# A change to a kernel

A Trainium2 kernel in Tile. Each change is traced through the code before it is run; then its result is given, and at the end why.

## The inputs

From the reference program:

~~~python
D_MODEL = 1024
BATCH = 1
SEQ = 1024
DEPTH = 1
N_HEADS = 8
N_KV_HEADS = 2
HEAD_DIM = 64
Q_WIDTH = N_HEADS * HEAD_DIM
KV_WIDTH = N_KV_HEADS * HEAD_DIM
ROPE_THETA = 500000.0
ROT_FRACTION = 4
IDX_HEADS = 8
IDX_DIM = 64
IDXQ_WIDTH = IDX_HEADS * IDX_DIM
TOPK_MAX = 256
Q_BLOCK = 128
CONV_DIM = 512
CONV_WIDTH = 3
N_BRANCHES = 2
IN_SPLIT_SIZES = (Q_WIDTH, KV_WIDTH, KV_WIDTH, IDXQ_WIDTH, IDX_DIM, IDX_HEADS,
                  CONV_DIM, CONV_DIM, CONV_DIM, N_BRANCHES * D_MODEL)
IN_WIDTH = Q_WIDTH + 2 * KV_WIDTH + IDXQ_WIDTH + IDX_DIM + IDX_HEADS + 3 * CONV_DIM + N_BRANCHES * D_MODEL
N_GROUPS = 4
EXPERTS_PER_GROUP = 8
N_EXPERTS = N_GROUPS * EXPERTS_PER_GROUP
EXPERT_TOPK = 2
D_EXPERT = 512
EXPERT_BLOCK = 128
LN_EPS = 1e-5
DEEPNORM_ALPHA = (2 * DEPTH) ** 0.25
DEEPNORM_BETA = (8 * DEPTH) ** -0.25
kernel_name = "hybrid_dsa_shortconv_hmoe_block"
_drawn_inputs = setup_inputs
def setup_inputs(seed: int = 0) -> dict:
    key = jax.random.key(seed)
    ks = jax.random.split(key, 20)
    nrm = jax.random.normal
    L = DEPTH
    v_lo = Q_WIDTH + KV_WIDTH
    v_hi = v_lo + KV_WIDTH
    w_in = nrm(ks[1], (L, D_MODEL, IN_WIDTH), jnp.float32) * D_MODEL ** -0.5
    w_in = w_in.at[:, :, v_lo:v_hi].multiply(DEEPNORM_BETA)
    return {
        "x": nrm(ks[0], (BATCH, SEQ, D_MODEL), jnp.float32),
        "w_in": w_in,
        "gate_bias": 0.01 * nrm(ks[2], (L, N_BRANCHES * D_MODEL), jnp.float32),
        "w_attn_up": nrm(ks[3], (L, Q_WIDTH, D_MODEL), jnp.float32) * Q_WIDTH ** -0.5 * DEEPNORM_BETA,
        "w_conv_up": nrm(ks[4], (L, CONV_DIM, D_MODEL), jnp.float32) * CONV_DIM ** -0.5 * DEEPNORM_BETA,
        "conv_w": nrm(ks[5], (L, CONV_WIDTH, CONV_DIM), jnp.float32) * CONV_WIDTH ** -0.5,
        "w_out": nrm(ks[6], (L, D_MODEL, D_MODEL), jnp.float32) * D_MODEL ** -0.5 * DEEPNORM_BETA,
        "ln1_g": 1.0 + 0.02 * nrm(ks[7], (L, D_MODEL), jnp.float32),
        "ln1_b": 0.02 * nrm(ks[8], (L, D_MODEL), jnp.float32),
        "router_group_w": nrm(ks[9], (L, D_MODEL, N_GROUPS), jnp.float32) * D_MODEL ** -0.5,
        "router_group_b": 0.01 * nrm(ks[10], (L, N_GROUPS), jnp.float32),
        "router_expert_w": nrm(ks[11], (L, N_GROUPS, D_MODEL, EXPERTS_PER_GROUP), jnp.float32) * D_MODEL ** -0.5,
        "router_expert_b": 0.01 * nrm(ks[12], (L, N_GROUPS, EXPERTS_PER_GROUP), jnp.float32),
        "w_gate_e": nrm(ks[13], (L, N_EXPERTS, D_MODEL, D_EXPERT), jnp.float32) * D_MODEL ** -0.5,
        "w_up_e": nrm(ks[14], (L, N_EXPERTS, D_MODEL, D_EXPERT), jnp.float32) * D_MODEL ** -0.5,
        "w_down_e": nrm(ks[15], (L, N_EXPERTS, D_EXPERT, D_MODEL), jnp.float32) * D_EXPERT ** -0.5 * DEEPNORM_BETA,
        "ln2_g": 1.0 + 0.02 * nrm(ks[16], (L, D_MODEL), jnp.float32),
        "ln2_b": 0.02 * nrm(ks[17], (L, D_MODEL), jnp.float32),
    }
def setup_inputs(seed=0):
    import zlib
    import numpy as np
    out = dict(_drawn_inputs(seed))
    spreads = {}
    factors = {'gate_bias': 41.528,
     'w_attn_up': 3.267,
     'router_group_b': 8.0,
     'router_expert_b': 21.19,
     'ln2_g': 8.152,
     'ln2_b': 8.206}
    for name, (base, spread) in spreads.items():
        noise = np.random.default_rng([zlib.crc32(name.encode()), seed]).standard_normal(out[name].shape)
        drawn = base * np.exp(spread * noise) if base else spread * noise
        out[name] = __import__('jax').numpy.asarray(drawn.astype(out[name].dtype))
    for name, factor in factors.items():
        out[name] = (out[name] * factor).astype(out[name].dtype)
    return out
~~~

## The kernel

This version passes the check below. Parts that the changes do not touch are left out, as marked.

~~~python
import math
from contextlib import ExitStack, contextmanager
import numpy as np
import concourse.bass as bass
import concourse.tile as tile
from concourse import mybir
F32 = mybir.dt.float32
F32R = mybir.dt.float32r
I16 = mybir.dt.int16
U16 = mybir.dt.uint16
I32 = mybir.dt.int32
AF = mybir.ActivationFunctionType
OP = mybir.AluOpType
AX = mybir.AxisListType
P = 128
S = 1024
D = 1024
KT = D // P
NB = S // P
NH = 8
HD = 64
NE = 32
DE = 512
TOPK = 256
LN_EPS = 1e-5
ALPHA = 2.0 ** 0.25
NEG = -1.0e30
NOVF = 15
QUOTA = {"w": 5, "c": 8, "a": 3, "g": 3}
LATE = 20000
AHEAD = 2
BATCH = 6
SPARE = (4, 5, 10, 15, 20, 25)
SPAGES = 8
PREFETCH = 5
FINE = 10
NT = 3
LAST = 4
DVE_NORM = (7,)
POOL_NORM = ()
FAST = ()
FINISH = {8: (5, 7), 9: (6,), 10: ()}
HIPAGES = 16
MINFILL = 400.
MINFILL0 = 800.
FILLEND = 32
ET = mybir.EngineType
class PageList:
    def __init__(self, pages):
        self.pages = pages
    def __getitem__(self, key):
        return self.pages[key[1] // 2][:, key[1] % 2]
def build(tc, I, out):
    nc = tc.nc
    es = ExitStack()
    PSUM = bass.MemoryType.PSUM
    const = es.enter_context(tc.tile_pool(name="const", bufs=1))
    dram = es.enter_context(tc.tile_pool(name="dram", bufs=1, space=bass.MemoryType.DRAM))
    ot_d = dram.tile([P, 4, S], F32, name="ot_d")
    qn_d = dram.tile([S, 512], F32, name="qn_d")
    ga_d = dram.tile([8, P, S], F32, name="ga_d")
    gc_d = dram.tile([8, P, S], F32, name="gc_d")
    h1_d = dram.tile([S, D], F32, name="h1_d")
    y_d = dram.tile([S, D], F32, name="y_d")
    def iota(shape, pattern, base, mult, name, pool=None):
        t = (pool or const).tile(shape, F32, name=name)
        nc.gpsimd.iota(t, pattern=pattern, base=base, channel_multiplier=mult,
                       allow_small_or_imprecise_dtypes=True)
        return t
    diff = iota([P, P], [[1, P]], 0, -1, "diff")
    ident = const.tile([P, P], F32, name="ident")
    nc.vector.tensor_scalar(ident, diff, 0.0, None, op0=OP.is_equal)
    bias01 = const.tile([P, 2 * P], F32, name="bias01")
    nc.vector.memset(bias01, 0.0)
    nc.vector.tensor_scalar(bias01[:, P:], diff, 0.0, NEG, op0=OP.is_gt, op1=OP.mult)
    cosb = const.tile([P, NB, 16], F32, name="cosb")
    nc.sync.dma_start(cosb, I["rope"][0])
    sinb = const.tile([P, NB, 16], F32, name="sinb")
    nc.sync.dma_start(sinb, I["rope"][1])
    gbias = const.tile([P, 16], F32, name="gbias")
    nc.sync.dma_start(gbias, I["gate_bias"])
    cw = const.tile([P, 4, 3], F32, name="cw")
    nc.sync.dma_start(cw, I["conv_w"])
    wis = const.tile([P, NB, 8], F32, name="wis")
    big = es.enter_context(tc.tile_pool(name="big", bufs=4))
    d1 = ExitStack()
    pg = d1.enter_context(tc.tile_pool(name="pg", bufs=1))
    def page(name, shape=(P, 1024), dt=F32, tag="w"):
        return pg.tile(list(shape), dt, name=name, tag=tag, bufs=QUOTA[tag])
    def prio(offset):
        @contextmanager
        def g():
            tc.cur_priority += offset
            yield
            tc.cur_priority -= offset
        return g()
    def chunk(name, shape, dt=F32R):
        return big.tile(list(shape), dt, name=name, tag="er")
    def part(name, shape, tag, bufs, dt=F32, pool=None):
        return (pool or kv).tile(list(shape), dt, name=name, tag=tag, bufs=bufs)
    def split(src, hi, lo, hi_eng="act", lo_eng="dve"):
        if hi_eng == "act":
            nc.scalar.activation(hi, src, AF.Copy)
        else:
            nc.vector.tensor_copy(hi, src)
        eng = nc.vector if lo_eng == "dve" else nc.gpsimd
        eng.tensor_tensor(lo, src, hi.bitcast(F32), op=OP.subtract)
    def load_split(src, r, h, l, lo_eng="dve"):
        nc.sync.dma_start(r, src)
        split(r, h, l, lo_eng=lo_eng)
    def mm3(ps, sh, sl, mh, ml, start, stop):
        nc.tensor.matmul(ps, sh, mh, start=start, stop=False)
        nc.tensor.matmul(ps, sh, ml, start=False, stop=False)
        nc.tensor.matmul(ps, sl, mh, start=False, stop=stop)
    dp = ExitStack()
    ps = dp.enter_context(tc.tile_pool(name="ps", bufs=2, space=PSUM))
    def psf(name, shape=(P, 512), tag="f"):
        return ps.tile(list(shape), F32, name=name, tag=tag, bufs={"f": 2, "l": 3, "tr": 2, "pv": 1}[tag])
    d0 = ExitStack()
    kv = d0.enter_context(tc.tile_pool(name="kv", bufs=1))
    def load_pair(name, i, cols, tag, w, rtag="w"):
        r = page("wr", [P, 2, cols], tag=rtag)
        h = page("wh", [P, 2, cols], F32R, tag)
        l = page("wl", [P, 2, cols], F32R, tag)
        load_split(I[name][:, 2 * i:2 * i + 2], r, h, l)
        w[0].extend((h[:, 0], h[:, 1]))
        w[1].extend((l[:, 0], l[:, 1]))
    xh, xl = [], []
    wa = [], []
    for i in range(KT):
        if i % 2 == 0:
            load_pair("w_a", i // 2, 328, "c", wa, "a")
        if i % 2 == 0:
            xs = chunk("xs", [P, 2, 2, S])
        h, l = xs[:, i % 2, 0], xs[:, i % 2, 1]
        load_split(I["xt"][:, i], page("xr"), h, l)
        xh.append(h)
        xl.append(l)
    kT = kv.tile([P, 3, S], F32R, name="kT")
    kiT = [page("kiT", dt=F32R, tag="g") for _ in range(2)]
    vhl = kv.tile([P, NB, 2, P], F32R, name="vhl")
    def load_nat(name, cols, tags):
        w = [], []
        for i in range(4):
            load_pair(name, i, cols, tags[i], w, "wg"[i % 2])
        return w
    def proj_nat(w, cols, t):
        p = psf("pj")
        for k in range(KT):
            mm3(p[:, :cols], xh[k][:, t * P:(t + 1) * P], xl[k][:, t * P:(t + 1) * P], w[0][k], w[1][k],
                k == 0, k == KT - 1)
        return p
    def rope(n, t, heads):
        c = cosb[:, t, :][:, None, :].to_broadcast([P, heads, 16])
        s0 = sinb[:, t, 0:8][:, None, :].to_broadcast([P, heads, 8])
        s1 = sinb[:, t, 8:16][:, None, :].to_broadcast([P, heads, 8])
        a = kv.tile([P, 8, 16], F32, name="ropea", tag="ropea", bufs=1)
        b = kv.tile([P, 8, 16], F32, name="ropeb", tag="ropeb", bufs=1)
        a, b = a[:, :heads], b[:, :heads]
        nc.gpsimd.tensor_tensor(b[:, :, 0:8], n[:, :, 8:16], s0, op=OP.mult)
        nc.gpsimd.tensor_tensor(b[:, :, 8:16], n[:, :, 0:8], s1, op=OP.mult)
        nc.gpsimd.tensor_tensor(a, n[:, :, 0:16], c, op=OP.mult)
        nc.gpsimd.tensor_tensor(n[:, :, 0:16], a, b, op=OP.add)
    def stack(n, flip=0):
        st = page("st", [P, NH, 2, HD], F32R, "a")
        n3 = n.rearrange("p (h d) -> p h d", h=NH)
        for a, h0, h1 in ((0, 0, NH - flip), (1, NH - flip, NH)):
            if h1 > h0:
                nc.vector.tensor_copy(st[:, h0:h1, a], n3[:, h0:h1])
                nc.gpsimd.tensor_tensor(st[:, h0:h1, 1 - a], n3[:, h0:h1], st[:, h0:h1, a].bitcast(F32),
                                        op=OP.subtract)
        return st
    def stack_T(st, qT, half):
        tr = psf("tr", (P, 4, P), "tr")
        for h in range(4):
            nc.tensor.transpose(tr[:, h], st[:, 4 * half + h].rearrange("p a d -> p (a d)").bitcast(F32), ident)
        nc.scalar.activation(qT[:, 4 * half:4 * half + 4], tr, AF.Copy)
    first = [psf("pj", tag="f" if t < 2 else "l") for t in range(5)]
    for k in range(KT):
        for t, p in enumerate(first):
            mm3(p[:, :328], xh[k][:, t * P:(t + 1) * P], xl[k][:, t * P:(t + 1) * P], wa[0][k], wa[1][k],
                k == 0, k == KT - 1)
    for t in range(NB):
        p = first[t] if t < 5 else proj_nat(wa, 328, t)
        kn = part("kn", [P, 3, HD], "u", 2)
        nc.scalar.activation(kn, p[:, 0:192].rearrange("p (h d) -> p h d", h=3), AF.Copy)
        pv_ = p[:, 192:320].rearrange("p (g d) -> p g d", g=2)
# ... lines 188 to 209 left out
    for t in range(2, NB):
        p = proj_nat(w, 512, t)
        qn = part("qn", [P, 512], "u", 2)
        nc.scalar.activation(qn, p, AF.Copy)
        rope(qn.rearrange("p (h d) -> p h d", h=NH), t, NH)
# ... lines 215 to 218 left out
        L = (t + 1) * P
        sc = kv.tile([P, L], F32, name=f"score{t}")
        score[t] = sc
        for h in range(NH):
            for n0 in range(0, L, 512):
                n1 = min(L, n0 + 512)
                a = psf("sc", tag="l")[:, :n1 - n0]
                nc.tensor.matmul(a, qT[:, h], kiT[0][:, n0:n1], start=True, stop=False)
                nc.tensor.matmul(a, qT[0:HD, h], kiT[1][0:HD, n0:n1], start=False, stop=True)
                rl = part("rl", [P, 512], "ah", 2)[:, :n1 - n0]
                nc.scalar.activation(rl, a, AF.Relu)
                if h == 0:
                    nc.vector.tensor_scalar(sc[:, n0:n1], rl, wis[:, t, 0:1], 0.0, op0=OP.mult, op1=OP.add)
                else:
                    nc.vector.scalar_tensor_tensor(sc[:, n0:n1], rl, wis[:, t, h:h + 1], sc[:, n0:n1],
                                                   op0=OP.mult, op1=OP.add)
        nc.vector.tensor_tensor(sc[:, L - P:L], sc[:, L - P:L], bias01[:, P:], op=OP.add)
    w = load_nat("w_q", 512, "cccc")
    for t in range(NB):
        p = proj_nat(w, 512, t)
        qn = part("qn", [P, 512], "u", 2)
        nc.scalar.activation(qn, p, AF.Copy)
        rope(qn.rearrange("p (h d) -> p h d", h=NH), t, NH)
        nc.sync.dma_start(qn_d[t * P:(t + 1) * P, :], qn)
    junk = kv.tile([P, S], U16, name="junk")
    keys = kv.tile([P, 18 * P], U16, name="keys")
    def topk(blocks):
        ng = len(blocks)
        V = nc.vector
        def tmp(name, dt=F32):
            return const.tile([P, ng], dt, name=f"{name}{blocks[0]}")
        cnt, acc, neg, sg, off, need = [tmp(n) for n in ("cnt", "acc", "neg", "sg", "off", "need")]
        hi, lo, msk = [tmp(n, I32) for n in ("thi", "tlo", "msk")]
        L = [(t + 1) * P for t in blocks]
        key = [keys[:, sum(L[:i]):sum(L[:i + 1])] for i in range(ng)]
        def count(op, dt, c, o):
            for i in range(ng):
                V.tensor_scalar(junk[:, :L[i]], key[i].bitcast(dt), c[:, i:i + 1], None, op0=op, op1=OP.add,
                                accum_out=o[:, i:i + 1])
        def descend(name, base, dt, above=None):
            c = tmp(name)
            V.memset(c, base + 32768.0)
            for bit in range(15, -1, -1):
                count(OP.is_ge, dt, c, cnt)
                if above is not None:
                    V.tensor_tensor(cnt, cnt, above, op=OP.add)
                step = float(1 << bit)
                V.tensor_scalar(acc, cnt, TOPK - 0.5, step, op0=OP.is_ge, op1=OP.mult)
                V.scalar_tensor_tensor(c, acc, -step / 2 if bit else -1.0, c, op0=OP.add, op1=OP.add)
            return c
        for i, t in enumerate(blocks):
            h = score[t].bitcast(I16)[:, 1::2]
            m = junk[:, :L[i]].bitcast(I16)
# ... lines 272 to 274 left out
        above = tmp("above")
# ... lines 276 to 278 left out
        V.tensor_scalar(off, neg, 65535.0, None, op0=OP.mult)
        for i, t in enumerate(blocks):
            low = score[t].bitcast(U16)[:, 0::2]
            V.tensor_scalar(junk[:, :L[i]], low, sg[:, i:i + 1], off[:, i:i + 1], op0=OP.mult, op1=OP.add)
# ... lines 283 to 288 left out
        V.tensor_scalar(hi, hi, 16, None, op0=OP.logical_shift_left)
        V.tensor_tensor(tl, tl, sg, op=OP.mult)
        V.tensor_tensor(lo, tl, off, op=OP.add)
        V.tensor_tensor(hi, hi, lo, op=OP.bitwise_or)
        for i, t in enumerate(blocks):
            s = score[t]
            T = hi.bitcast(F32)[:, i:i + 1]
            jk, cm = junk[:, :L[i]], key[i]
            V.tensor_scalar(jk, s, T, None, op0=OP.is_gt, op1=OP.add, accum_out=cnt[:, i:i + 1])
            V.tensor_scalar(jk, s, T, None, op0=OP.is_equal)
            V.tensor_scalar(need[:, i:i + 1], cnt[:, i:i + 1], -1.0, float(TOPK), op0=OP.mult, op1=OP.add)
            V.tensor_tensor_scan(cm, jk, jk, 0.0, op0=OP.add, op1=OP.bypass)
            V.scalar_tensor_tensor(cm, cm, need[:, i:i + 1], jk, op0=OP.is_le, op1=OP.mult)
            V.scalar_tensor_tensor(s, s, T, cm, op0=OP.is_gt, op1=OP.add)
            nc.scalar.activation(s, s, AF.Copy, bias=NEG, scale=-NEG)
    def load_col(j, rtag="a"):
        r = page("cr", [P, KT, P], tag=rtag)
        h = page("ch", [P, KT, P], F32R)
        l = page("cl", [P, KT, P], F32R)
        load_split(I["w_ct"][j], r, h, l, "pool")
        return h, l
    def proj_col(j, use):
        h, l = load_col(j)
        for n in range(2):
            c = slice(n * 512, n * 512 + 512)
            p = psf("pc")
            for k in range(KT):
                mm3(p, h[:, k], l[:, k], xh[k][:, c], xl[k][:, c], k == 0, k == KT - 1)
            use(p, c)
    def load_up(name, j):
        w = page("uw", [P, 2, 4, P], F32R)
        load_split(I[name][j], part("ur", [P, 4, P], "u", 2), w[:, 0], w[:, 1], "pool")
        return w
    convh, convl = [], []
    conv_y = {}
    def conv_in(i):
        cc = page("cc", tag="g")
        proj_col(3 * i, lambda p, c: nc.scalar.activation(cc[:, c], p, AF.Copy))
        proj_col(3 * i + 1, lambda p, c: nc.vector.tensor_tensor(cc[:, c], p, cc[:, c], op=OP.mult))
        y = page("y", tag="g")
        nc.vector.tensor_scalar(y, cc, cw[:, i, 2:3], None, op0=OP.mult)
        nc.vector.scalar_tensor_tensor(y[:, 1:], cc[:, :S - 1], cw[:, i, 1:2], y[:, 1:], op0=OP.mult, op1=OP.add)
        nc.vector.scalar_tensor_tensor(y[:, 2:], cc[:, :S - 2], cw[:, i, 0:1], y[:, 2:], op0=OP.mult, op1=OP.add)
        conv_y[i] = y
    def conv_out(i):
        y = conv_y[i]
        h = page("convh", dt=F32R, tag="c")
        l = page("convl", dt=F32R, tag="c")
        def gated(p, c):
            nc.vector.tensor_tensor(y[:, c], p, y[:, c], op=OP.mult)
            split(y[:, c], h[:, c], l[:, c], lo_eng="pool")
        proj_col(3 * i + 2, gated)
        convh.append(h)
        convl.append(l)
    def up_half(uw, xh, xl, n, p):
        for k in range(4):
            mm3(p, uw[:, 0, k], uw[:, 1, k], xh(k), xl(k), k == 0, k == 3)
            yield
    def gconv_tile(j):
        uw = load_up("w_cu", j)
        g = page("g", tag="g")
        proj_col(12 + j, lambda p, c: nc.scalar.activation(g[:, c], p, AF.Sigmoid, bias=gbias[:, 8 + j:9 + j],
                                                           scale=1.0))
        for n in range(2):
            c = slice(n * 512, n * 512 + 512)
            p = psf("pu")
            for _ in up_half(uw, lambda k: convh[k][:, c], lambda k: convl[k][:, c], n, p):
                pass
            nc.vector.tensor_tensor(g[:, c], p, g[:, c], op=OP.mult)
        nc.sync.dma_start(gc_d[j], g)
    def gattn():
        for j in range(8):
            g = page("g", tag="g")
            h, l = load_col(20 + j, "w")
            for n in range(2):
                c = slice(n * 512, n * 512 + 512)
                p = psf("pc")
                for k in range(KT):
                    mm3(p, h[:, k], l[:, k], xh[k][:, c], xl[k][:, c], k == 0, k == KT - 1)
                    if k == KT - 1:
                        nc.scalar.activation(g[:, c], p, AF.Copy)
                        if n:
                            nc.sync.dma_start(ga_d[j], g)
                    yield
    att, mt = {}, []
    def load_att(n, i, h, l, tag):
        load_split(ot_d[:, 2 * i:2 * i + 2, n * 512:(n + 1) * 512], page("ar", [P, 2, 512], tag=tag), h, l)
    def merge(n):
        for _ in range(2):
            mt.append(chunk("mt", [P, 8, 2, 256]))
        ah, al = att[n]
        c = slice(n * 512, n * 512 + 512)
        for j in range(8):
            uw = load_up("w_au", j)
            gg = page("gg", [P, 2, 512], tag="ga"[j % 2])
            nc.sync.dma_start(gg[:, 0], ga_d[j][:, c])
            nc.sync.dma_start(gg[:, 1], gc_d[j][:, c])
            nc.scalar.activation(gg[:, 0], gg[:, 0], AF.Sigmoid, bias=gbias[:, j:j + 1], scale=1.0)
            p = psf("pu")
            for k, _ in enumerate(up_half(uw, lambda k: ah[:, k], lambda k: al[:, k], n, p)):
                if k == 3:
                    nc.vector.tensor_tensor(gg[:, 0], p, gg[:, 0], op=OP.mult)
                    nc.vector.tensor_tensor(gg[:, 1], gg[:, 0], gg[:, 1], op=OP.add)
                    for q in range(2):
                        split(gg[:, 1, q * 256:(q + 1) * 256], mt[2 * n + q][:, j, 0], mt[2 * n + q][:, j, 1])
                yield
    for c in range(5):
        if c < 4:
            conv_in(c)
        if c > 0:
            conv_out(c - 1)
    for j in range(8):
        gconv_tile(j)
    qTs, oTs = {}, {}
    def att_query(b):
        qn = part("aqn", [P, 512], "ah", 2)
        nc.sync.dma_start(qn, qn_d[b * P:(b + 1) * P, :])
        st = stack(qn, 4)
        qTs[b] = page("qT", [P, NH, P], F32R, "a")
        for half in range(2):
            yield 512
            stack_T(st, qTs[b], half)
    probs = {}
    def att_probs(b, hp):
        L = (b + 1) * P
        bias = bias01[:, (1 - b) * P:2 * P] if b < 2 else score[b]
        g = hp // 2
        gs = slice(g * HD, g * HD + HD)
        qT = qTs[b]
        pr = probs[b, hp] = []
        for h in (2 * hp, 2 * hp + 1):
            p = page("p", tag="c")
            mx = part("mx", [P, 4], "mx", 8)
            for n0 in range(0, L, 512):
                n1 = min(L, n0 + 512)
                a = psf("lg", tag="l")[:, :n1 - n0]
                nc.tensor.matmul(a, qT[:, h], kT[:, g, n0:n1], start=True, stop=False)
                nc.tensor.matmul(a, qT[gs, h], kT[gs, 2, n0:n1], start=False, stop=True)
                nc.vector.tensor_tensor_reduce(out=p[:, n0:n1], in0=a, in1=bias[:, n0:n1], scale=1.0,
                                               scalar=mx[:, 0:1] if n0 else -3.0e38,
                                               op0=OP.add, op1=OP.max, accum_out=mx[:, n0 // 512:n0 // 512 + 1])
                if n1 < L:
# ... lines 431 to 435 left out
            nc.gpsimd.tensor_tensor(p[:, :L], p[:, :L], mx[:, 0:1].to_broadcast([P, L]), op=OP.mult)
            pr.append(p)
            yield n1 - n0
    def att_values(b, hp):
        g = hp // 2
        if hp == 0:
            oTs[b] = part("oT", [P, 4, P], "ah", 2)
        oT = oTs[b]
        pr = probs.pop((b, hp))
        o = psf("pv", (P, 256), "pv")
        halves = {}
        def products(k0, n):
            ph, pl = halves[k0]
            for i, w in enumerate((ph, pl)):
                for kk in range(n):
                    k = k0 + kk
                    nc.tensor.matmul(o, vhl[:, k, g], w[:, kk].rearrange("p a q -> p (a q)"), start=k + i == 0,
                                     stop=k == b and i == 1)
        banks = [(k0, min(2, b + 1 - k0)) for k0 in range(0, b + 1, 2)]
        for i, (k0, n) in enumerate(banks):
            tr = psf("tr", (P, 2, 2, P), "tr")
            for kk in range(n):
                for a in range(2):
                    nc.tensor.transpose(tr[:, kk, a], pr[a][:, (k0 + kk) * P:(k0 + kk + 1) * P], ident)
            ph = part("ph", [P, 2, 2, P], "pt", 4, F32R)
            pl = part("pl", [P, 2, 2, P], "pt", 4, F32R)
            split(tr[:, :n], ph[:, :n], pl[:, :n])
            halves[k0] = ph, pl
# ... lines 464 to 467 left out
        products(*banks[-1])
        ob = part("ob", [HD, 256], "ob", 1)
        nc.scalar.activation(ob, o[HD:P], AF.Copy)
        nc.vector.tensor_tensor(oT[0:HD, hp], o[0:HD, 0:P], ob[:, 0:P], op=OP.add)
# ... lines 472 to 485 left out
    for i in range(FILLEND):
        const_w = MINFILL if i >= 8 else MINFILL0
        if i < len(units):
            L = (units[i][0] + 1) * P
# ... lines 490 to 496 left out
    for _ in att_query(0):
        pass
    for i in range(len(units) + AHEAD):
        gens = []
        if i >= AHEAD:
            gens.append(att_values(*units[i - AHEAD]))
        if i % 4 == 0 and i // 4 + 1 < NB:
            gens.append(att_query(i // 4 + 1))
        if i < len(units):
            gens.append(att_probs(*units[i]))
        elif done == 1:
            fill = merge(0)
            done = 2
        while gens:
            for gn in list(gens):
                cost = next(gn, None)
                if cost is None:
                    gens.remove(gn)
                    continue
                if done == 2:
                    next(fill, None)
                    continue
                credit += ratio * (cost + (MINFILL if i >= 8 else MINFILL0))
                while credit > 0:
                    credit -= 1536
                    if next(fill, 0) == 0 and done == 0:
                        done = 1
                        a = chunk("att0", [P, 2, 4, 512])
                        for k in range(2):
                            load_att(0, k, a[:, 0, 2 * k:2 * k + 2], a[:, 1, 2 * k:2 * k + 2], "w")
                        att[0] = a[:, 0], a[:, 1]
    assert done == 2
    ath = [page("ath", [P, 2, 512], F32R, "c") for _ in range(4)]
    for i in range(2):
        load_att(1, i, ath[i], ath[2 + i], "c")
    att[1] = PageList(ath[0:2]), PageList(ath[2:4])
    for _ in fill:
        pass
    for _ in merge(1):
        pass
    d0.close()
    d1b = ExitStack()
    wo = d1b.enter_context(tc.tile_pool(name="wo", bufs=1))
    ovr = es.enter_context(tc.tile_pool(name="ovr", bufs=1, side="right"))
    dr = ExitStack()
    rt = dr.enter_context(tc.tile_pool(name="rt", bufs=1, side="right"))
    wr = rt.tile([P, KT, 36], F32, name="wr")
    nc.sync.dma_start(wr, I["w_router"])
    rb = rt.tile([P, 36], F32, name="rb")
    nc.sync.dma_start(rb, I["b_router"].to_broadcast([P, 36]))
    lgt = rt.tile([P, NB, 36], F32, name="lgt")
    ones = rt.tile([P, P], F32, name="ones")
    nc.vector.memset(ones, 1.0)
    woh, wol = [], []
    for i in range(KT):
        if i in (2, 3, 6, 7):
            h = wo.tile([P, D], F32R, name=f"woh{i}")
            l = wo.tile([P, D], F32R, name=f"wol{i}")
        else:
            h = page("woh", dt=F32R, tag="w" if i in (4, 5) else "c")
            l = page("wol", dt=F32R, tag="w" if i in (4, 5) else "c")
        load_split(I["w_out"][:, i], page("wor", tag="c"), h, l)
        woh.append(h)
        wol.append(l)
    def norm_params(pool, i):
        g = pool("lng")
        nc.sync.dma_start(g, I["ln"][2 * i:2 * i + 1].to_broadcast([P, D]))
        b = pool("lnb")
        nc.sync.dma_start(b, I["ln"][2 * i + 1:2 * i + 2].to_broadcast([P, D]))
        return g, b
    def layer_norm(s, st, g, b, o, sq):
        nc.vector.tensor_scalar(st[:, 1:2], st[:, 0:1], -1.0 / D, None, op0=OP.mult)
        nc.scalar.activation(sq, s, AF.Square, bias=st[:, 1:2], scale=1.0, accum_out=st[:, 2:3])
        nc.vector.tensor_scalar(st[:, 3:4], st[:, 2:3], 1.0 / D, LN_EPS, op0=OP.mult, op1=OP.add)
        nc.scalar.activation(st[:, 4:5], st[:, 3:4], AF.Sqrt)
        nc.vector.reciprocal(st[:, 5:6], st[:, 4:5])
        nc.vector.scalar_tensor_tensor(o, s, st[:, 1:2], g, op0=OP.add, op1=OP.mult)
        for c in (slice(0, D // 2), slice(D // 2, D)):
            nc.vector.scalar_tensor_tensor(o[:, c], o[:, c], st[:, 5:6], b[:, c], op0=OP.mult, op1=OP.add)
    g1, b1 = norm_params(lambda n: page(n, tag="c"), 0)
    iota32 = iota([P, NE], [[1, NE]], 0, 0, "iota32")
    iota128 = iota([P, P], [[1, P]], 0, 0, "iota128")
    tokm = iota([P, NB], [[P, NB]], -2 * S, 1, "tokm")
    pcol = iota([P, 1], [[0, 1]], 0, 1, "pcol")
    upper = rt.tile([P, P], F32, name="upper")
    nc.vector.tensor_scalar(upper, diff, 0.0, None, op0=OP.is_gt)
    V = nc.vector
    gates = const.tile([P, 2, NB], F32, name="gates")
    M = [ovr.tile([P, NB, NE], F32, name=f"M{k}") for k in range(2)]
    R = [rt.tile([P, NB, 2, NE], F32, name=f"R{k}") for k in range(2)]
    msum = rt.tile([P, NB, NE], F32, name="msum")
    mpre = rt.tile([P, NB + 1, NE], F32, name="mpre")
    pos = ovr.tile([P, 2, NB], F32, name="pos")
    V.memset(mpre[:, 0], 0.0)
    early = rt.tile([P, 2 * NE], F32, name="early")
    def choose(b0, b1, inline):
        n = b1 - b0
        bs = slice(b0, b1)
        def small(name, shape):
            return rt.tile([P] + list(shape), F32, name=f"{name}{b0}")
        def first_max(vals, m, name):
            mxv = small(name + "m", [n])
            V.tensor_reduce(mxv, vals, axis=AX.X, op=OP.max)
            eq = small(name + "q", [n, m])
            V.tensor_tensor(eq, vals, mxv[:, :, None].to_broadcast([P, n, m]), op=OP.is_equal)
            V.scalar_tensor_tensor(eq, eq, -64.0, iota32[:, :m][:, None, :].to_broadcast([P, n, m]), op0=OP.mult,
                                   op1=OP.add)
            ix = small(name + "i", [n])
            V.tensor_reduce(ix, eq, axis=AX.X, op=OP.min)
            return mxv, ix
        def onehot(o, ix, m, base):
            V.scalar_tensor_tensor(o, ix[:, :, None].to_broadcast([P, n, m]), base,
                                   iota32[:, :m][:, None, :].to_broadcast([P, n, m]), op0=OP.add, op1=OP.is_equal)
            return o
# ... lines 611 to 622 left out
        def odds():
            ge = small("ge", [n, 4])
            V.tensor_tensor(ge, gl, gmax[:, :, None].to_broadcast([P, n, 4]), op=OP.subtract)
            V.tensor_tensor(v1, v1, v0, op=OP.subtract)
            nc.scalar.activation(ge, ge, AF.Exp)
            nc.scalar.activation(v1, v1, AF.Exp)
            return ge
        if inline:
            ge = odds()
        for k, ix in enumerate((i0, i1)):
            V.scalar_tensor_tensor(ix, grp, 8.0, ix, op0=OP.mult, op1=OP.add)
            onehot(M[k][:, bs], ix, NE, 64.0 * 9)
# ... lines 635 to 638 left out
        def weights(ge):
            pgrp = small("pgrp", [n])
            V.tensor_reduce(pgrp, ge, axis=AX.X, op=OP.add)
            V.tensor_scalar(v0, v1, 1.0, None, op0=OP.add)
            V.tensor_tensor(v0, v0, pgrp, op=OP.mult)
            V.reciprocal(gates[:, 0, bs], v0)
            V.tensor_tensor(gates[:, 1, bs], gates[:, 0, bs], v1, op=OP.mult)
            for k in range(2):
                nc.gpsimd.tensor_tensor(R[k][:, bs, 1], M[k][:, bs],
                                        gates[:, k, bs][:, :, None].to_broadcast([P, n, NE]), op=OP.mult)
        def places():
            pp = psf("pj")
            nc.tensor.matmul(pp[:, :w], upper, msum[:, bs].rearrange("p t e -> p (t e)"), start=True, stop=False)
            nc.tensor.matmul(pp[:, :w], ones, mpre[:, bs].rearrange("p t e -> p (t e)"), start=False, stop=True)
            for k in range(2):
                nc.gpsimd.tensor_tensor(R[k][:, bs, 0], M[k][:, bs],
                                        tokm[:, bs][:, :, None].to_broadcast([P, n, NE]), op=OP.mult)
            if inline:
                weights(ge)
            tmp = small("tmp", [2, n, NE])
            for k in range(2):
                V.tensor_tensor(tmp[:, k], M[k][:, bs], pp[:, :w].rearrange("p (t e) -> p t e", t=n), op=OP.mult)
            V.tensor_reduce(pos[:, :, bs], tmp, axis=AX.X, op=OP.add)
            ohs = {}
            for t in range(b0, b1):
                for k in range(2):
                    ohs[t, k] = rt.tile([P, P], F32, name="oh", tag="oh", bufs=12)
                    V.tensor_scalar(ohs[t, k], iota128, pos[:, k, t:t + 1], None, op0=OP.is_equal)
            return ohs
        def collect(p, ohs):
            for i, (t, k) in enumerate(ohs):
                nc.tensor.matmul(p[:, 0:2 * NE], ohs[t, k], R[k][:, t].rearrange("p a e -> p (a e)"),
                                 start=i == 0, stop=i == len(ohs) - 1)
        return places, odds, weights, collect
    xns, h1s = {}, {}
    def mix(t, between):
        xn = xns[t] = page("xn", tag="g")
        nc.sync.dma_start(xn, I["x"][t * P:(t + 1) * P, :])
        st = part("lnst", [P, 8], "lnst", 2, pool=pg)
        cs = slice(t % 2 * P, t % 2 * P + P)
        for n in range(2):
            c = slice(n * 512, n * 512 + 512)
            p = psf("mix", tag="l")
            for i, k in enumerate((2, 3, 6, 7, 0, 1, 4, 5)):
                mm3(p, mt[t // 2][:, k, 0, cs], mt[t // 2][:, k, 1, cs], woh[k][:, c], wol[k][:, c],
                    i == 0, i == KT - 1)
            V.scalar_tensor_tensor(xn[:, c], xn[:, c], ALPHA, p, op0=OP.mult, op1=OP.add,
                                   accum_out=st[:, 6 + n:7 + n])
            if n == 0:
                between()
        V.tensor_tensor(st[:, 0:1], st[:, 6:7], st[:, 7:8], op=OP.add)
        h1 = h1s[t] = page("h1", tag="a")
        layer_norm(xn, st, g1, b1, h1, h1)
        nc.sync.dma_start(h1_d[t * P:(t + 1) * P, :], h1)
    hTs = {}
    def turn(t):
        h1, xn = h1s.pop(t), xns.pop(t)
        nc.scalar.activation(xn, h1, AF.Copy, scale=ALPHA)
        nc.sync.dma_start(y_d[t * P:(t + 1) * P, :], xn)
        hT = hTs[t] = page("h1T", [P, KT, P], tag="a")
        for half in range(2):
            tr = psf("tr", (P, 4, P), "tr")
            for k in range(4):
                kk = 4 * half + k
                nc.tensor.transpose(tr[:, k], h1[:, kk * P:(kk + 1) * P], ident)
            nc.scalar.activation(hT[:, 4 * half:4 * half + 4], tr, AF.Copy)
    def logits(t):
        hT = hTs.pop(t)
        p = psf("pj")
        for k in range(KT):
            nc.tensor.matmul(p[:, :36], hT[:, k], wr[:, k], start=k == 0, stop=k == KT - 1)
        V.tensor_tensor(lgt[:, t], p[:, :36], rb, op=OP.add)
    gidx = const.tile([P, NE], I32, name="gidx")
    gate = const.tile([P, NE], F32, name="gate")
    for t in range(NB):
        mix(t, lambda: turn(t - 1) if t else None)
        if t:
            logits(t - 1)
        if t == BATCH:
            places, odds, weights, collect = choose(0, BATCH, False)
    ohs = places()
    weights(odds())
# ... lines 721 to 730 left out
    sp = d2.enter_context(tc.tile_pool(name="sp", bufs=SPAGES))
    hp_ = d2.enter_context(tc.tile_pool(name="hp", bufs=HIPAGES))
    xgp = d2.enter_context(tc.tile_pool(name="xgp", bufs=1))
    def hpage(name, dt=F32):
        return hp_.tile([P, 1024], dt, name=name, tag="w")
    def spage(name, dt=F32):
        return sp.tile([P, 1024], dt, name=name, tag="p")
    def mpage(name, shape=(P, 1024), dt=F32, tag="m", bufs=5):
        return mg.tile(list(shape), dt, name=name, tag=tag, bufs=bufs)
    xg = []
    for i in range(3):
        t_ = xgp.tile([P, D], F32, name=f"xg{i}")
        nc.gpsimd.memset(t_, 0.0)
        xg.append(t_)
    raw, parts, xT, gu, act, hT = {}, {}, {}, {}, {}, {}
    def w_load(i, e, c, load):
        if i in SPARE:
            raw[e, c] = [spage("er") for _ in range(4)]
            for j, r in enumerate(raw[e, c]):
                load(r, c, j)
        else:
            r = big.tile([P, 4, 1024], F32, name="er", tag="er")
            raw[e, c] = [r[:, j] for j in range(4)]
            if i < len(chunks) - FINE:
                load(r, c)
            else:
                for j in range(4):
                    load(r[:, j], c, j)
    def split_hi(e, c):
        parts[e, c] = [hpage("eh", F32R) for _ in range(4)], []
        for j, h in enumerate(parts[e, c][0]):
            nc.scalar.activation(h, raw[e, c][j], AF.Copy)
    def split_lo(e, c):
        hi, lo = parts[e, c]
        r = raw.pop((e, c))
        for j in range(4):
            lo.append(hpage("el", F32R))
            eng = nc.gpsimd if j == 3 else V
            eng.tensor_tensor(lo[j], r[j], hi[j].bitcast(F32), op=OP.subtract)
    def w_split(e, c, pool=True):
        r = raw.pop((e, c))
        parts[e, c] = [], []
        for j in range(4):
            for x in parts[e, c]:
                x.append(hpage("eh", F32R))
            split(r[j], parts[e, c][0][j], parts[e, c][1][j], lo_eng="pool" if pool and j == 3 else "dve")
    def gather(e, gi):
        nc.gpsimd.indirect_dma_start(out=xg[e % 3], out_offset=None, in_=h1_d,
                                     in_offset=bass.IndirectOffsetOnAxis(ap=gi, axis=0),
                                     bounds_check=S - 1, oob_is_err=False)
    def tokens_T(e):
        xT[e] = [mpage(n, [P, KT, P], F32R, "m", 5) for n in ("exh", "exl")]
        for half in range(2):
            tr = ps2.tile([P, 4, P], F32, name="etr", tag="etr")
            for k in range(4):
                kk = 4 * half + k
                nc.tensor.transpose(tr[:, k], xg[e % 3][:, kk * P:(kk + 1) * P], ident)
            split(tr, xT[e][0][:, 4 * half:4 * half + 4], xT[e][1][:, 4 * half:4 * half + 4])
    def gate_up(e, c, half):
        if half == 0:
            gu[e, c] = ps2.tile([P, DE], F32, name=f"gu{c}", tag=f"gu{c}")
        hi, lo = parts[e, c]
        for k in range(4 * half, 4 * half + 4):
            cs = slice((k % 2) * DE, (k % 2 + 1) * DE)
            mm3(gu[e, c], xT[e][0][:, k], xT[e][1][:, k], hi[k // 2][:, cs], lo[k // 2][:, cs], k == 0, k == KT - 1)
        if half == 0:
            return
# ... lines 798 to 802 left out
    def hidden_T(e):
        hT[e] = mpage("hT", [P, 2, 4, P], F32R, "m", 5)
        tr = ps2.tile([P, 4, P], F32, name="etr", tag="etr")
        for k in range(4):
            nc.tensor.transpose(tr[:, k], act[e][:, k * P:(k + 1) * P], ident)
        split(tr, hT[e][:, 0], hT[e][:, 1])
    def down(e, gt, between=None):
        py = ps2.tile([P, D], F32, name="py", tag="py", bufs=1)
# ... lines 811 to 820 left out
        nc.scalar.activation(yo, py, AF.Copy, scale=gt)
        return yo
    def scatter(yo, si):
        nc.gpsimd.indirect_dma_start(out=y_d, out_offset=bass.IndirectOffsetOnAxis(ap=si, axis=0),
                                     in_=yo, in_offset=None, bounds_check=S - 1, oob_is_err=False, compute_op=OP.add)
    late = {}
    def keep(e, yo, gt=None):
        oh = spage("loh", F32R)
        yh, yl = ([hp_.tile([P, 512], F32R, name="yh", tag="w") for n in range(2)] for w in range(2))
        V.tensor_scalar(oh, iota_s, gidxf[:, e:e + 1], None, op0=OP.is_equal)
        for n in range(2):
            c = slice(n * 512, n * 512 + 512)
            if gt is None:
                split(yo[:, c], yh[n], yl[n])
            else:
                nc.scalar.activation(yh[n], yo[:, c], AF.Copy, scale=gt)
                V.scalar_tensor_tensor(yl[n], yo[:, c], gt, yh[n].bitcast(F32), op0=OP.mult, op1=OP.subtract)
        late[e] = oh, yh, yl
    def load_expert(e):
        def load(r, c, j=None):
            w = I["w_e"][e][:, 4096 * c:4096 * (c + 1)].rearrange("p (j n) -> p j n", j=4)
            nc.sync.dma_start(r, w if j is None else w[:, j])
        return load
    chunks = [(0, 0)]
# ... lines 845 to 847 left out
    def next_load(i):
        if i < len(chunks):
            w_load(i, *chunks[i], load_expert(chunks[i][0]))
    for i in range(PREFETCH):
        next_load(i)
    with tc.manual_schedule(engines={ET.PE, ET.DVE, ET.Activation, ET.Pool}):
# ... lines 854 to 864 left out
        cnts = ovr.tile([P, NE], F32, name="cnts")
        V.tensor_copy(cnts, pc[:, :NE])
        dr.close()
        mg = d2.enter_context(tc.tile_pool(name="mg", bufs=1))
        ovp = d2.enter_context(tc.tile_pool(name="ovp", bufs=1))
        dp.close()
        ps2 = d2.enter_context(tc.tile_pool(name="ps2", bufs=2, space=PSUM))
# ... lines 872 to 876 left out
    if True:
        for i, (e, c) in enumerate(chunks):
# ... lines 879 to 881 left out
            if c == 2:
                yo = down(e, gate[:, e:e + 1], (lambda: hidden_T(NE - 1)) if e == NE - 2 else None)
                if e < NE - NT:
                    scatter(yo, gidx[:, e:e + 1])
                else:
                    if e < NE - 1:
                        keep(e, yo)
                    late[e] += yo,
                continue
            gate_up(e, c, 0)
            if c == 0 and e > 0:
                hidden_T(e - 1)
            if c == 1:
                if e == NE - NT - 1:
# ... lines 896 to 898 left out
                    gidxf = const.tile([P, NE], F32, name="gidxf")
# ... lines 900 to 906 left out
    warm = const.tile([P, 1], F32, name="warm")
    def second_norm(rows):
        yr = [big.tile([P, 4, 1024], F32, name="yr", tag="er") for _ in range(2)]
        ys = [yr[t // 4][:, t % 4] for t in range(NB)]
        sts = [mg.tile([P, 8], F32, name="lnst", tag="lnst", bufs=NB) for t in range(NB)]
        ps_, done = {}, {}
        for t, y in enumerate(ys):
            nc.sync.dma_start(y, y_d[t * P:(t + 1) * P, :])
        def products(t, lo, hi):
            for n in range(2):
                if lo == 0:
                    ps_[t, n] = ps2.tile([P, DE], F32, name=f"gu{n}", tag=f"gu{n}")
                for i in range(lo, hi):
                    oh, yh, yl, _ = rows[i]
                    for w in (yh, yl):
                        nc.tensor.matmul(ps_[t, n], oh[:, t * P:(t + 1) * P], w[n], start=i == 0 and w is yh,
                                         stop=i == len(rows) - 1 and w is yl)
        def add(t, n):
            y, c = ys[t], slice(n * 512, n * 512 + 512)
            V.scalar_tensor_tensor(y[:, c], ps_[t, n], 1.0, y[:, c], op0=OP.mult, op1=OP.add,
                                   accum_out=sts[t][:, 6 + n:7 + n])
        def square(t):
            y, st, sq = ys[t], sts[t], hpage("sq")
            if rows:
                V.tensor_scalar(st[:, 1:2], st[:, 6:7], st[:, 7:8], -1.0 / D, op0=OP.add, op1=OP.mult)
            else:
                nc.scalar.activation(sq, y, AF.Copy, accum_out=st[:, 0:1])
                V.tensor_scalar(st[:, 1:2], st[:, 0:1], -1.0 / D, None, op0=OP.mult)
            nc.scalar.activation(sq, y, AF.Square, bias=st[:, 1:2], scale=1.0, accum_out=st[:, 2:3])
        def root(t):
            st = sts[t]
            V.tensor_scalar(st[:, 3:4], st[:, 2:3], 1.0 / D, LN_EPS, op0=OP.mult, op1=OP.add)
            nc.scalar.activation(st[:, 4:5], st[:, 3:4], AF.Sqrt)
        def scale(t):
            y, st = ys[t], sts[t]
            V.reciprocal(st[:, 5:6], st[:, 4:5])
            if t not in DVE_NORM:
                V.tensor_tensor(st[:, 1:2], st[:, 1:2], st[:, 5:6], op=OP.mult)
                nc.scalar.activation(y, y, AF.Identity, bias=st[:, 1:2], scale=st[:, 5:6])
                if t not in FAST:
                    nc.gpsimd.tensor_tensor(y, y, g2, op=OP.mult)
                if t in POOL_NORM:
                    nc.gpsimd.tensor_tensor(y, y, b2, op=OP.add)
        def finish(t):
            y, st = ys[t], sts[t]
            if t in DVE_NORM:
                V.scalar_tensor_tensor(y, y, st[:, 1:2], g2, op0=OP.add, op1=OP.mult)
                V.scalar_tensor_tensor(y, y, st[:, 5:6], b2, op0=OP.mult, op1=OP.add)
            elif t not in POOL_NORM:
                if t in FAST:
                    V.tensor_tensor(y, y, g2, op=OP.mult)
                V.tensor_tensor(y, y, b2, op=OP.add)
            nc.sync.dma_start(out[t * P:(t + 1) * P, :], y)
# ... lines 960 to 962 left out
        for t in range(NB + 3):
            if t < NB and rows:
                products(t, len(rows) - 1 if t < 2 else 0, len(rows))
            if 0 < t <= NB:
                root(t - 1)
# ... lines 968 to 972 left out
            if 0 < t <= NB:
                scale(t - 1)
            for f in FINISH.get(t, [t - 3] if t > 2 else []):
                finish(f)
    with tc.manual_schedule(engines={ET.DVE, ET.Activation, ET.Pool}):
        nc.scalar.activation(warm, act[NE - 1][:, 0:1], AF.Sqrt, scale=0.0)
        second_norm([late[e] for e in late])
    tensor_order.close()
    nbx = ovr.tile([P, NE], F32, name="nbx")
    nbi = ovr.tile([P, NE], I32, name="nbi")
# ... lines 983 to 985 left out
    oend = const.tile([P, NE], F32, name="oend")
    V.tensor_tensor_scan(oend, nbx, nbx, 0.0, op0=OP.add, op1=OP.bypass)
    obase = ovr.tile([P, NE], F32, name="obase")
    V.tensor_tensor(obase, oend, nbx, op=OP.subtract)
    ovs = const.tile([P, 2, NB], F32, name="ovs")
    ovm = ovr.tile([P, 2, NB], F32, name="ovm")
    for k in range(2):
        tmp = ovr.tile([P, NB, NE], F32, name="tmpo", tag="tmpo")
# ... lines 994 to 999 left out
    nov = const.tile([P, 1], I32, name="nov")
    V.tensor_copy(nov, oend[:, NE - 1:NE])
    it = const.tile([P, 1], F32, name="it")
    V.memset(it, 0.0)
    dg = const.tile([P, 2, NB, 2], F32, name="dg")
# ... lines 1005 to 1009 left out
    with tc.For_i(0, n_over, 1):
        ov = ovp.tile([P, 2 * NB], F32, name="ov", tag="ov")
        sc_ = ovp.tile([P, 4], F32, name="osc", tag="osc")
        V.tensor_scalar(sc_[:, 0:1], it, -128.0, None, op0=OP.mult)
        V.tensor_scalar(ov, ovs.rearrange("p k t -> p (k t)"), sc_[:, 0:1], None, op0=OP.add)
        po = ps2.tile([P, DE], F32, name="gu0", tag="gu0")
        for i in range(2 * NB):
            oh = ovp.tile([P, P], F32, name="oh2", tag="oh2", bufs=2)
# ... lines 1018 to 1020 left out
        oi = ovp.tile([P, 8], I32, name="oi", tag="oi")
        og = ovp.tile([P, 4], F32, name="og", tag="og")
        V.tensor_scalar(oi[:, 0:1], po[:, 0:1], 2.0 * S, None, op0=OP.add)
        V.tensor_copy(og[:, 0:1], po[:, 1:2])
        em = ovp.tile([P, NE], F32, name="em", tag="em")
# ... lines 1026 to 1029 left out
        def load(r, c):
            nc.gpsimd.indirect_dma_start(out=r.rearrange("p j n -> p (j n)"), out_offset=None, in_=w_rows,
                                         in_offset=bass.IndirectOffsetOnAxis(ap=oi[:, 1 + c:2 + c], axis=0),
                                         bounds_check=NE * P * 3 - 1, oob_is_err=False)
        gather(0, oi[:, 0:1])
        for c in range(3):
# ... lines 1036 to 1044 left out
        V.tensor_scalar(sc_[:, 3:4], it, 2.0 * S, None, op0=OP.mult)
        for i, e in enumerate(late):
            V.tensor_tensor(oi[:, 4 + i:5 + i], gidxf[:, e:e + 1], sc_[:, 3:4], op=OP.add)
            scatter(late[e][3], oi[:, 4 + i:5 + i])
        second_norm([])
        V.tensor_scalar(it, it, 1.0, None, op0=OP.add)
    d2.close()
    es.close()
def pack(inputs):
# ... lines 1054 to 1056 left out
    def tiled(m):
        return c(m.reshape(-1, P, m.shape[1]).transpose(1, 0, 2))
# ... lines 1059 to 1071 left out
    o["w_ct"] = c(np.stack([tiled(m) for m in cols]))
    for n, s in (("w_cu", "w_conv_up"), ("w_au", "w_attn_up")):
        o[n] = c(a[s][0].reshape(4, P, 8, P).transpose(2, 1, 0, 3))
    o["w_out"] = tiled(a["w_out"][0])
# ... lines 1076 to 1080 left out
    o["ln"] = c(np.stack([a["ln1_g"][0], a["ln1_b"][0], a["ln2_g"][0], a["ln2_b"][0]]))
    ge = a["w_gate_e"][0].reshape(NE, KT, P, DE).transpose(0, 2, 1, 3).reshape(NE, P, -1)
    ue = a["w_up_e"][0].reshape(NE, KT, P, DE).transpose(0, 2, 1, 3).reshape(NE, P, -1)
    de = a["w_down_e"][0].reshape(NE, 4, P, D).transpose(0, 2, 1, 3).reshape(NE, P, -1)
    o["w_e"] = c(np.concatenate([ge, ue, de], 2))
# ... lines 1086 to 1092 left out
def kernel(**inputs):
    import concourse.bacc as _bacc
    from concourse.bass_utils import run_bass_kernel_spmd as _run
    arrays = pack(inputs)
    nc = _bacc.Bacc("TRN2", target_bir_lowering=False, num_devices=1)
    I = {n: nc.dram_tensor(f"in_{n}", a.shape, mybir.dt.from_np(a.dtype), kind="ExternalInput").ap()
         for n, a in arrays.items()}
    out = nc.dram_tensor("out_h", (S, D), F32, kind="ExternalOutput").ap()
    with tile.TileContext(nc, schedule_with_timeline_sim=True) as tc:
        build(tc, I, out)
    r = _run(nc, [{f"in_{n}": a for n, a in arrays.items()}], core_ids=[0])
    return r.results[0]["out_h"].reshape(1, S, D)
~~~

## The check

Each version is built for the chip and then run in the instruction-level simulator with its race detector on. The run must end, and the outputs must be finite and agree with the reference within bounds. A version can fail by a data race, a semaphore race, a deadlock, NaN or inf, wrong values, a read of memory that it has not written, or a refusal by the build. The simulator fills memory that was never written with NaN and refuses most reads of bytes that still belong to an earlier tile. Tile gives a tile its slot at its first write; tiles of one tag take their slots in the order in which the code first writes them, while other ready work may be reordered; a deadlock over slots is found when the kernel is built.

## Change 1, to the kernel above

~~~diff
--- before.py
+++ after.py
@@ -34,6 +34,7 @@
 SPAGES = 8
 PREFETCH = 5
 FINE = 10
+ORDER = (0, 1, 2, 3, 6, 7, 4, 5)
 NT = 3
 LAST = 4
 DVE_NORM = (7,)
@@ -315,9 +316,10 @@
             for k in range(KT):
                 mm3(p, h[:, k], l[:, k], xh[k][:, c], xl[k][:, c], k == 0, k == KT - 1)
             use(p, c)
-    def load_up(name, j):
+    def load_up(name, j, late=False):
         w = page("uw", [P, 2, 4, P], F32R)
-        load_split(I[name][j], part("ur", [P, 4, P], "u", 2), w[:, 0], w[:, 1], "pool")
+        r = page("ur", [P, 4, P], tag="a") if late else part("ur", [P, 4, P], "u", 2)
+        load_split(I[name][j], r, w[:, 0], w[:, 1], "pool")
         return w
     convh, convl = [], []
     conv_y = {}
@@ -379,8 +381,8 @@
         ah, al = att[n]
         c = slice(n * 512, n * 512 + 512)
         for j in range(8):
-            uw = load_up("w_au", j)
-            gg = page("gg", [P, 2, 512], tag="ga"[j % 2])
+            uw = load_up("w_au", j, n == 1)
+            gg = page("gg", [P, 2, 512], tag="g" if n else "ga"[j % 2])
             nc.sync.dma_start(gg[:, 0], ga_d[j][:, c])
             nc.sync.dma_start(gg[:, 1], gc_d[j][:, c])
             nc.scalar.activation(gg[:, 0], gg[:, 0], AF.Sigmoid, bias=gbias[:, j:j + 1], scale=1.0)
@@ -532,8 +534,6 @@
     att[1] = PageList(ath[0:2]), PageList(ath[2:4])
     for _ in fill:
         pass
-    for _ in merge(1):
-        pass
     d0.close()
     d1b = ExitStack()
     wo = d1b.enter_context(tc.tile_pool(name="wo", bufs=1))
@@ -547,8 +547,8 @@
     lgt = rt.tile([P, NB, 36], F32, name="lgt")
     ones = rt.tile([P, P], F32, name="ones")
     nc.vector.memset(ones, 1.0)
-    woh, wol = [], []
-    for i in range(KT):
+    woh, wol = {}, {}
+    for i in ORDER:
         if i in (2, 3, 6, 7):
             h = wo.tile([P, D], F32R, name=f"woh{i}")
             l = wo.tile([P, D], F32R, name=f"wol{i}")
@@ -556,8 +556,7 @@
             h = page("woh", dt=F32R, tag="w" if i in (4, 5) else "c")
             l = page("wol", dt=F32R, tag="w" if i in (4, 5) else "c")
         load_split(I["w_out"][:, i], page("wor", tag="c"), h, l)
-        woh.append(h)
-        wol.append(l)
+        woh[i], wol[i] = h, l
     def norm_params(pool, i):
         g = pool("lng")
         nc.sync.dma_start(g, I["ln"][2 * i:2 * i + 1].to_broadcast([P, D]))
@@ -574,6 +573,8 @@
         for c in (slice(0, D // 2), slice(D // 2, D)):
             nc.vector.scalar_tensor_tensor(o[:, c], o[:, c], st[:, 5:6], b[:, c], op0=OP.mult, op1=OP.add)
     g1, b1 = norm_params(lambda n: page(n, tag="c"), 0)
+    for _ in merge(1):
+        pass
     iota32 = iota([P, NE], [[1, NE]], 0, 0, "iota32")
     iota128 = iota([P, P], [[1, P]], 0, 0, "iota128")
     tokm = iota([P, NB], [[P, NB]], -2 * S, 1, "tokm")
@@ -679,7 +680,7 @@
         for n in range(2):
             c = slice(n * 512, n * 512 + 512)
             p = psf("mix", tag="l")
-            for i, k in enumerate((2, 3, 6, 7, 0, 1, 4, 5)):
+            for i, k in enumerate(ORDER):
                 mm3(p, mt[t // 2][:, k, 0, cs], mt[t // 2][:, k, 1, cs], woh[k][:, c], wol[k][:, c],
                     i == 0, i == KT - 1)
             V.scalar_tensor_tensor(xn[:, c], xn[:, c], ALPHA, p, op0=OP.mult, op1=OP.add,
~~~

### Trace

1. The diff, hunk by hunk.
 - A new constant `ORDER = (0, 1, 2, 3, 6, 7, 4, 5)`.
 - `load_up` gains `late`. When true, the raw page `ur` comes from `page(..., tag="a")` rather than `kv` tag `u`. `uw` keeps tag `w`.
 - `merge` passes `n == 1` as `late`; for n = 1 `gg` is always tag `g`, for n = 0 it still alternates `g`/`a`.
 - `for _ in merge(1)` is removed from before `d0.close()`.
 - `woh`/`wol` become dicts filled in `ORDER`. Tags per index are unchanged: 2, 3, 6, 7 in pool `wo`, 0 and 1 in `c`, 4 and 5 in `w`, raw `wor` in `c`.
 - `merge(1)` is inserted after `g1, b1 = norm_params(...)`.
 - `mix` enumerates `ORDER` instead of `(2, 3, 6, 7, 0, 1, 4, 5)`.

2. `ORDER` in `mix`. It holds each of 0..7 once. `i == 0` gives start on k = 0 and `i == KT - 1` gives stop on k = 5. Both `mt[...][:, k]` and `woh[k]` are indexed by k, so the same eight products are summed in another order, and the dict lookups all succeed. Numerically this is only fp32 rounding.

3. `load_up(..., late=True)`. Does the raw page fit? `[P, 4, P]` is 512 fp32, 2 KiB, in a 4 KiB page of tag `a`. `load_split` writes it by DMA, then `split` reads it with ScalarE and, for `lo_eng="pool"`, GpSimd. All of this is SBUF, so the operands are legal. `w[:, 0]` and `w[:, 1]` are each `[P, 4, P]`, matching.

4. Does `merge(1)` use anything of the closed pool `kv`? With `late`, `ur` no longer does. `psf("pu")` is from `ps`, open until `dp.close()`. `ath` is from `pg`, `mt` from `big`, `gbias` from `const`. `ga_d`/`gc_d` are DRAM. Nothing of `kv` is touched after `d0.close()`. That suspicion falls away.

5. Tags `a` and `g` in `merge(1)`. `a` has 3 slots: one `ur` per j, dead after its split. `g` has 3: one `gg` per j, dead after the splits into `mt`. Later `xn` (`g`) and `h1` (`a`) come in code order after them. For `er`, 4 slots: `att0` and two `mt` of n = 0, then two `mt` of n = 1; `att0` ends with `merge(0)`, whose generator `fill` is drained before. No fault in these tags.

6. Tag `c`, 8 slots. Which pages are live when the `w_out` loads start? `ath = [page("ath", [P, 2, 512], F32R, "c") for _ in range(4)]`, written by two `load_att(1, i, ath[i], ath[2 + i], "c")`, each with a raw `ar` in `c`. The `ar` pages die after their split. The four `ath` pages are read by `up_half(uw, lambda k: ah[:, k], lambda k: al[:, k], ...)` in `merge(1)`, for every j up to 7. Their last reader therefore lies after the `w_out` loads in the code. Formerly `merge(1)` came first and the four were free by then.

7. First writes of tag `c` by hand, `ath` holding 4 slots:
 - i = 0: `wor0` (5), `woh0` (6), `wol0` (7). After the subtract `wor0` dies: 6 live.
 - i = 1: `wor1` by DMA (7), `woh1` by the ScalarE copy (8). Now `wol1`, written by `eng.tensor_tensor(lo, src, hi.bitcast(F32), ...)`, which reads `wor1` and `woh1`. Both must stay until that instruction has run.
 
 Live: 4 `ath`, `woh0`, `wol0`, `wor1`, `woh1`, which is 8. `wol1` needs a ninth. `woh0`, `wol0` and `woh1` have their last reads in `mix`, after `merge(1)` has made `mt[2]` and `mt[3]`; even `mix(0)` is no way out, since it needs `woh[1]`/`wol[1]` too. So `wol1` can get a slot only when an `ath` page is released, that is, after `merge(1)`'s last reads.

8. Can `merge(1)` run ahead while `wol1` waits? It first writes no `c` page, since `gg` is `g`, `ur` is `a`, `uw` is `w`. Other ready work may be reordered, so on tag `c` alone this would be a wait and not a cycle.

9. Tag `w`, 5 slots, first writes in code order after the change: `woh4`, `wol4`, `woh5`, `wol5` (indices 4 and 5 of the `w_out` loop), then the eight `uw` of `merge(1)`. Capacity is not the trouble: 4 + 1 = 5 would let one `uw` at a time rotate. The order is: `uw` for j = 0 may not be first written before `woh4` is. `woh4` is written by `nc.scalar.activation(hi, src, AF.Copy)` from `wor4`. `wor4` is `page("wor", tag="c")`, behind `wor2`, `wor3`, `wor6`, `wor7` and `wol1` in tag `c`.

10. The chain closed up:
 - `wol1` waits for an `ath` slot in `c`.
 - `ath` pages wait for `merge(1)`'s matmuls.
 - those matmuls wait for `uw` in `w`.
 - `uw` waits behind `woh4` in `w`.
 - `woh4` waits for `wor4` in `c`.
 - `wor4` waits behind `wol1` in `c`.
 
 Could any link open? A partial release of `ath` does not help: every `ath` page is read first at j = 0 of `merge(1)`, which already needs `uw`. The earlier `uw` pages belong to `gconv_tile` and `merge(0)` and are no substitute. The left-out lines of `att_probs` handle `p` pages that die before this place, and leftover live `c` pages could only make it tighter. Placing 4 and 5 last in `ORDER` moves `wor4` further behind in `c` but does not create the cycle; `wol1` precedes them in either order.

11. The moved block's other reads. `mt` is appended in the order n = 0, then n = 1, as before, and `mix` comes after both. `g1`, `b1` are two more `c` pages first written before `merge(1)` in code; `merge(1)` does not read them, and they also queue behind `wol1`. No uninitialised read shows up.

12. Weighing. Values, operands, the closed pool and tags `a`, `g`, `er` hold. The cycle through tags `c` and `w` depends on no timing: eight `c` slots are full of pages whose release needs `merge(1)`, and `merge(1)` cannot obtain its first `w` page. Slot allocation takes place at build, so the forecast is a deadlock found there, before any simulated run.

Verdict before the run: it deadlocks (chance of passing: 4 in 100).

### Result

The version deadlocked.

~~~text
DeadlockException: Deadlock detected!
Tile gg_6615 (needed by I-6616, InstDMACopy from kernel.py::386) is waiting for a slot of tag 'g' of pool 'pg' (bufs=3); all of that tag's slots are held by gg_6531, gg_6559, gg_6587.
Tile ur_6611 (needed by I-6612, InstDMACopy from kernel.py::110) is waiting for a slot of tag 'a' of pool 'pg' (bufs=3); all of that tag's slots are held by ur_6527, ur_6555, ur_6583.
Tile wol_6479 (needed by I-6483, InstTensorTensor from kernel.py::108) is waiting for a slot of tag 'c' of pool 'pg' (bufs=8); all of that tag's slots are held by ath_6275, ath_6276, ath_6277, ath_6278, woh_6472, woh_6478, wol_6473, wor_6480.
If the tiles on a line above must be live at the same time, raise bufs= for their tag or give some of them another tag.
  line 1102, in kernel: with tile.TileContext(nc, schedule_with_timeline_sim=True) as tc:
~~~

## Trying a fix

Step 7 already counts the ninth page: `ath_6275` to `ath_6278`, `woh_6472`, `wol_6473`, `woh_6478` and `wor_6480` hold all eight `c` slots while `wol_6479` waits. Step 10 closes the cycle; `ur_6611` and `gg_6615` only queue behind it. Moving `wor` to `w` removes the ninth page.

~~~diff
--- before.py
+++ after.py
@@ -556,5 +556,5 @@
             h = page("woh", dt=F32R, tag="w" if i in (4, 5) else "c")
             l = page("wol", dt=F32R, tag="w" if i in (4, 5) else "c")
-        load_split(I["w_out"][:, i], page("wor", tag="c"), h, l)
+        load_split(I["w_out"][:, i], page("wor", tag="w"), h, l)
         woh[i], wol[i] = h, l
     def norm_params(pool, i):
~~~

Tag `c` then holds four `ath` and four weight pages, exactly 8; `g1` and `b1` merely wait for `merge(1)`. Tag `w` peaks at `woh4`, `wol4`, `wor5`, `woh5`, `wol5`, exactly 5; once `wor5` is released, one slot remains for each `uw` in turn. The space total is unchanged. The risk is the lack of slack: a page kept live by a left-out line would block again. The new summation order changes only rounding. Chance of passing: 88 in 100.

The patched version passed the check.

The run confirms that `wor` in tag `w` cures the fault with every hunk of the change kept; the patched version was not run on a chip. It bears out the forecast's counts of 8 and 5 only so far as no slot deadlock remains. It takes room in `w` only until each `wor` page has been split. That `merge(1)` may be left one slot for its `uw` pages comes from the change itself, as step 9 counts, and `g1`, `b1` still wait for `ath` pages. No other printed place needs mending.

## Why change 1 failed

The rule is given with the check: tiles of one tag are first written in code order, and each takes its slot at its first write. So a page loaded early can block a later block in another tag. Before the change, `merge(1)` stood ahead of the `w_out` loop: its `uw` pages came first in `w`, and its last reads freed the `ath` pages for `wol1`.

On a chip. The build stops while the instructions are being ordered, so no program exists and nothing reaches a chip.

The trace in hindsight. The forecast was right. Steps 7, 9 and 10 decided it, and they hold. Step 8's claim that work of `merge(1)` can run ahead is borne out by the `ur` and `gg` pages that took all three slots of `a` and of `g`. The message does not name tag `w`, so the return through it rests on the code; the patched version did not test it alone. It does fit step 9's count: four weight pages and one rotating `uw` page are enough in `w`. The message lists no `p` page among the holders of `c`, which settles step 10's remark on the left-out lines as far as the stall goes.

To carry over. When a consumer block is moved below loads that share its inputs' tag, count the live pages of that tag at each load with those inputs still held. Then check whether the block's own first writes queue, in another tag, behind pages that depend on the stalled load.
